# One hybrid layer step: adaptive norms, short convolution, state-space scan, MLP

A Trainium2 kernel in Tile, and a series of changes to it. Each change is traced through the code, then its result is given.

The kernel streams a list `wins` of weight windows: `load_w` fetches a weight tile, `split_w` turns it into high and low `F32R` parts, and `product` accumulates three matmul terms per k-tile in a PSUM `mm` tile of two banks (window 2 uses two `aux` tiles instead). From window 2 on, a window with an evac function has its product evacuated at the start of the next window (windows 0 and 1 are evacuated just before the loop), and side work (convolution, scan, norms, sample state) is queued with `at(q, w, ...)` under the key `4 * w + q` and run after quarter `q` of window `w`. Activations live in one `act` tag of 63 SBUF slots, and short PSUM results live in four `aux` slots. The scan for head pair `j` runs as `scan_w`, `scan_m`, `scan1`, `scan2` and `scan3`, which hand tiles to each other through `scan[j]`. Accesses to one tile are ordered as the code issues them, so the hook order decides which value a later step reads.

## The inputs

The reference program's inputs, by name, type and shape:

~~~text
x_prompt: float32 [1, 512, 1024]
x_sample: float32 [8, 1, 1024]
c_prompt: float32 [1, 1024]
c_sample: float32 [8, 1024]
state_shortconv: float32 [1, 8, 2, 1024]
state_ssm_conv: float32 [1, 8, 3, 3072]
state_ssm: float32 [1, 8, 32, 64, 128]
w_ada: float32 [1, 1024, 6144]
b_ada: float32 [1, 6144]
norm1_g: float32 [1, 1024]
w_in: float32 [1, 1024, 10272]
conv_a_w: float32 [1, 3, 1024]
w_a_out: float32 [1, 1024, 1024]
conv_b_w: float32 [1, 4, 3072]
conv_b_b: float32 [1, 3072]
dt_bias: float32 [1, 32]
a_log: float32 [1, 32]
d_skip: float32 [1, 32]
ssm_norm_g: float32 [1, 2048]
w_b_out: float32 [1, 2048, 1024]
w_o: float32 [1, 1024, 1024]
norm2_g: float32 [1, 1024]
w_mlp1: float32 [1, 1024, 4096]
w_mlp2: float32 [1, 4096, 1024]
norm_f_g: float32 [1024]
~~~

## The kernel

This version passes the check below.

~~~python
from contextlib import ExitStack
import concourse.bass as bass
import concourse.tile as tile
from concourse import mybir
from concourse._compat import with_exitstack
from concourse.masks import make_identity, make_upper_triangular
F32 = mybir.dt.float32
F32R = mybir.dt.float32r
BF16 = mybir.dt.bfloat16
AF = mybir.ActivationFunctionType
ALU = mybir.AluOpType
AX = mybir.AxisListType
PSUM = bass.MemoryType.PSUM
DRAM = bass.MemoryType.DRAM
P = 128
D = 1024
KT = D // P
NP = 512
NS = 8
T = NP + NS
TH = T // 2
NC = NP // P
NPAIR = 16
NXB = 24
NFF = 32
SLOT = 532
NSLOT = 63
EPS = 1e-6
C_B, C_C, C_H, C_Z, C_X = 0, 1024, 2048, 3072, 5120
C_DT, C_GA, C_GB = 8192, 8224, 9248
@with_exitstack
def tile_hybrid_step(
    ctx: ExitStack,
    tc: tile.TileContext,
    x_prompt, x_sample, c_prompt, c_sample, state_shortconv, state_ssm_conv, state_ssm,
    w_ada, b_ada, norm1_g, w_in, conv_a_w, w_a_out, conv_b_w, conv_b_b, dt_bias, a_log,
    d_skip, ssm_norm_g, w_b_out, w_o, norm2_g, w_mlp1, w_mlp2, norm_f_g,
    y_prompt, y_sample, nsc_prompt, nbc_prompt, nss_prompt, nsc_sample, nbc_sample, nss_sample,
):
    nc = tc.nc
    x_prompt, x_sample = x_prompt[0], x_sample.rearrange("b l d -> (b l) d")
    w_ada, w_in, w_a_out, w_b_out = w_ada[0], w_in[0], w_a_out[0], w_b_out[0]
    w_o, w_mlp1, w_mlp2 = w_o[0], w_mlp1[0], w_mlp2[0]
    V, S, G, PE, SY = nc.vector, nc.scalar, nc.gpsimd, nc.tensor, nc.sync
    cp = ctx.enter_context(tc.tile_pool(name="cp", bufs=1))
    wp = ctx.enter_context(tc.tile_pool(name="wp", bufs=3))
    ap = ctx.enter_context(tc.tile_pool(name="ap", bufs=NSLOT))
    sp = ctx.enter_context(tc.tile_pool(name="sp", bufs=4))
    pp = ctx.enter_context(tc.tile_pool(name="pp", bufs=2, space=PSUM))
    dp = ctx.enter_context(tc.tile_pool(name="dp", bufs=1, space=DRAM))
    ctx.enter_context(tc.manual_schedule(engines={
        mybir.EngineType.PE, mybir.EngineType.Activation, mybir.EngineType.DVE, mybir.EngineType.SP,
        mybir.EngineType.Pool}))
    uid = [0]
    def nm(s):
        uid[0] += 1
        return f"{s}_{uid[0]}"
    def const(shape, name, dtype=F32):
        return cp.tile(shape, dtype, name=name, tag=name)
    def act(name, dtype=F32):
        return ap.tile([P, SLOT], dtype, name=nm(name), tag="act", bufs=NSLOT)
    def pre(name):
        return ap.tile([P, SLOT], F32, name=nm(name), tag="pre", bufs=3)
    def small(shape, name):
        return sp.tile(shape, F32, name=nm(name), tag="small", bufs=4)
    def aux(name):
        return pp.tile([P, 512], F32, name=nm(name), tag="aux", bufs=4)
    def mmtile(name):
        return pp.tile([P, 2, 512], F32, name=nm(name), tag="mm", bufs=2)
    def halves(ap_):
        return ap_.rearrange("p (h c) -> p h c", h=2)
    def chunks(ap_):
        return ap_.rearrange("p (c q) -> p c q", c=NC)
    def tt(out, in0, in1, op):
        V.tensor_tensor(out=out, in0=in0, in1=in1, op=op)
    def stt(out, in0, scalar, in1, op0=ALU.mult, op1=ALU.add):
        V.scalar_tensor_tensor(out=out, in0=in0, scalar=scalar, in1=in1, op0=op0, op1=op1)
    def ts_(out, in0, s1, s2=None, op0=ALU.mult, op1=ALU.add):
        if s2 is None:
            V.tensor_scalar(out=out, in0=in0, scalar1=s1, scalar2=None, op0=op0)
        else:
            V.tensor_scalar(out=out, in0=in0, scalar1=s1, scalar2=s2, op0=op0, op1=op1)
    def a_copy(out, in_, func=AF.Copy, **kw):
        S.activation(out=out, in_=in_, func=func, **kw)
    def mm(out, lhsT, rhs, start=True, stop=True):
        PE.matmul(out, lhsT=lhsT, rhs=rhs, start=start, stop=stop)
    xa = {}
    def load_xa(c, h):
        xa[c, h] = t = act("xa")
        src = x_prompt[c * P:(c + 1) * P] if c < NC else x_sample
        SY.dma_start(out=t[0:P if c < NC else NS, 0:512], in_=src[:, h * 512:(h + 1) * 512])
    for c in range(2):
        load_xa(c, 0)
    cl = wp.tile([P, KT, 256], F32, name="cl", tag="w", bufs=3).rearrange("p k n -> p (k n)")
    SY.dma_start(out=cl[0:1, 0:D], in_=c_prompt)
    SY.dma_start(out=cl[1:9, 0:D], in_=c_sample)
    for c, h in ((2, 0), (3, 0), (4, 0), (4, 1), (0, 1), (1, 1), (2, 1), (3, 1)):
        load_xa(c, h)
    ident = const([P, P], "ident")
    make_identity(nc, ident)
    cT = const([P, KT, 32], "cT")
    ssq = const([P, 5, 2], "ssq")
    G.memset(cT, 0.0)
    G.memset(ssq, 1.0)
    pw0, pw1, pw2 = act("pw"), act("pw"), act("pw")
    p1, p2, sta, stb = pw0[:, 0:P], pw0[:, P:2 * P], pw2[:, 0:P], pw2[:, P:2 * P]
    r0 = 0
    P1 = {}
    for keys, src, n in ((("b_ada",), b_ada[0].rearrange("(n p) -> n p", p=P), 48),
                         (("n1",), norm1_g[0].rearrange("(n p) -> n p", p=P), 8),
                         (("cbb",), conv_b_b[0].rearrange("(n p) -> n p", p=P), 24),
                         (("ca0", "ca1", "ca2"), conv_a_w[0].rearrange("k (n p) -> (k n) p", p=P), 8),
                         (("n2",), norm2_g[0].rearrange("(n p) -> n p", p=P), 8),
                         (("ng",), ssm_norm_g[0].rearrange("(n p) -> n p", p=P), 16)):
        G.dma_start(out=p1[r0:r0 + n * len(keys), :], in_=src)
        for key in keys:
            P1[key] = r0
            r0 += n
    G.dma_start(out=p2[0:96, :], in_=conv_b_w[0].rearrange("k (n p) -> (k n) p", p=P))
    ones = const([P, P], "ones")
    G.memset(ones, 1.0)
    tri = const([P, P], "tri")
    make_upper_triangular(nc, tri, val=1.0, diag=True)
    wdt = act("wdt")[:, 0:256].rearrange("p (k n) -> p k n", n=32)
    G.dma_start(out=wdt, in_=w_in[:, C_DT:C_DT + 32].rearrange("(k p) n -> p k n", p=P))
    bc_rows = state_ssm_conv[0].rearrange("b k (t p) -> (b k t) p", p=P)
    G.dma_start(out=pw1[:, 0:384].rearrange("r (g p) -> r g p", p=P),
                in_=bc_rows[0:384].rearrange("(g r) p -> r g p", r=P))
    G.dma_start(out=pw1[0:120, 384:512], in_=bc_rows[384:504])
    G.dma_start(out=stb[0:72, :], in_=bc_rows[504:576])
    G.dma_start(out=sta, in_=state_shortconv[0].rearrange("b k (t p) -> (b k t) p", p=P))
    bias_h = const([P, 32], "bias_h")
    G.dma_start(out=bias_h, in_=dt_bias.partition_broadcast(P).rearrange("q o h -> q (o h)"))
    alog_h = const([P, 32], "alog_h")
    G.dma_start(out=alog_h, in_=a_log.partition_broadcast(P).rearrange("q o h -> q (o h)"))
    dsk_h = const([P, 32], "dsk_h")
    G.dma_start(out=dsk_h, in_=d_skip.partition_broadcast(P).rearrange("q o h -> q (o h)"))
    dtt = const([P, 5, 32], "dtt")
    G.memset(dtt, 0.0)
    ssf = const([P, 5, KT], "ssf")
    G.memset(ssf, 1.0)
    wd = [act("wd", F32R)[:, 0:512].rearrange("p (k n) -> p k n", n=P) for _ in range(2)]
    for i in range(2):
        G.memset(wd[i].bitcast(F32), 0.0)
    mod = {}
    def load_ada(prms, blk):
        out = []
        for prm in prms:
            c0 = D * prm + 256 * blk
            for i in range(2):
                half = []
                for kh in range(2):
                    t = act("wa")
                    v = t[:, 0:512].rearrange("p (k n) -> p k n", n=P)
                    SY.dma_start(out=v, in_=w_ada[512 * kh:512 * kh + 512, c0 + i * P:c0 + (i + 1) * P]
                                 .rearrange("(k p) n -> p k n", p=P))
                    half.append(v)
                out.append(half)
        return out
    def ada_block(wt, prms, blk, gkey=None):
        ps = aux("pada")
        for k in range(KT):
            for j in range(4):
                mm(ps[32 * j:32 * j + 32, 0:P], cT[:, k, :], wt[j][k // 4][:, k % 4, :], k == 0, k == KT - 1)
        ms = sp.tile([P, P], F32, name=nm("ms"), tag="ms", bufs=2)
        a_copy(ms, ps[:, 0:P])
        def rest():
            ps2 = aux("padt")
            PE.transpose(ps2[:, 0:P], ms, ident)
            view = ps2[:, 0:P].rearrange("p (j r) -> p j r", j=4)
            for i, prm in enumerate(prms):
                m = const([P, 2, 9], f"mod_{prm}_{blk}")
                tt(m, view[:, 2 * i:2 * i + 2, 0:9],
                   par("b_ada", 8 * prm + 2 * blk, 2).unsqueeze(2).to_broadcast([P, 2, 9]), ALU.add)
                if gkey and prm in (1, 4):
                    stt(m, m, 1.0, par(gkey, 2 * blk, 2).unsqueeze(2).to_broadcast([P, 2, 9]), ALU.add, ALU.mult)
                mod[prm, blk] = m
        return rest
    def mp(prm, k):
        return mod[prm, k // 2][:, k % 2, 0:1]
    def msm(prm, k):
        return mod[prm, k // 2][:, k % 2, 1:9]
    wins, tiles, splits = [], {}, {}
    hooks, mid, end = {}, 1, 3
    mats = {"in": w_in, "a": w_a_out, "b": w_b_out, "o": w_o, "m1": w_mlp1, "m2": w_mlp2}
    def win(mat, r0, c0, i, xs, evac=None, first=True, last=True, n1=TH):
        wins.append(((mat, r0, c0), i, xs, evac, first, last, n1))
    def load_w(key):
        if key not in tiles:
            mat, r0, c0 = key
            t = wp.tile([P, KT, 256], F32, name=nm("wt"), tag="w", bufs=3)
            SY.dma_start(out=t, in_=mats[mat][r0:r0 + D, c0:c0 + 256].rearrange("(k p) n -> p k n", p=P))
            tiles[key] = t
    def split_w(n):
        key, i = wins[n][0:2]
        src = tiles[key][:, :, i * P:(i + 1) * P]
        hi = wp.tile([P, KT, P], F32R, name=nm("wh"), tag="wh", bufs=3)
        lo = wp.tile([P, KT, P], F32R, name=nm("wl"), tag="wl", bufs=3)
        a_copy(hi, src)
        (G if n < 3 else V).tensor_tensor(out=lo, in0=src, in1=hi.bitcast(F32), op=ALU.subtract)
        splits[n] = (hi, lo)
    def half(ps, h):
        return ps[h] if isinstance(ps, list) else ps[:, h, :]
    def product(ps, n, ks):
        hi, lo = splits[n]
        xs, first, last, n1 = wins[n][2](), *wins[n][4:7]
        for k in ks:
            xh, xl = xs[k]
            for i, (w_, x_) in enumerate(((hi, xh), (hi, xl), (lo, xh))):
                for h in range(2):
                    nh = n1 if h else TH
                    mm(half(ps, h)[:, 0:nh], w_[:, k, :], x_[:, h * TH:h * TH + nh],
                       first and k == 0 and i == 0, last and k == KT - 1 and i == 2)
    def split(v, n=T):
        hi = act("hi", F32R)
        lo = act("lo", F32R)
        a_copy(hi[:, 0:n], v[:, 0:n])
        tt(lo[:, 0:n], v[:, 0:n], hi.bitcast(F32)[:, 0:n], ALU.subtract)
        return hi, lo
    def at(q, w, fn, *args):
        hooks.setdefault(4 * w + q, []).append((fn, args))
    def run(w, q):
        while 4 * w + q in hooks:
            for fn, args in hooks.pop(4 * w + q):
                fn(*args)
    rst = const([P, 11, NXB], "rst")
    xs_all = const([P, NS, NPAIR], "xs_all")
    bexp = const([P, NS, NPAIR], "bexp")
    cexp = const([P, NS, NPAIR], "cexp")
    szs = const([P, NPAIR, NS], "szs")
    mst = const([P, 10, KT], "mst")
    xbc, szt = {}, {}
    ct, btok, cbm = {}, {}, {}
    ys = [None] * NPAIR
    def xbc_evac(ps, w, t):
        raw, cv = act("raw"), act("cv")
        views = ([(halves(raw[:, 0:T]), halves(cv[:, 0:T]), ps[:, :, 0:TH])] if not isinstance(ps, list) else
                 [(raw[:, h * TH:(h + 1) * TH], cv[:, h * TH:(h + 1) * TH], ps[h][:, 0:TH]) for h in range(2)])
        for r_, c_, p_ in views:
            a_copy(r_, p_)
            a_copy(c_, p_, AF.Identity, scale=par2[:, 72 + t:73 + t], bias=par("cbb", t))
        for k in (2, 1, 0):
            stt(cv[:, 3 - k:NP], raw[:, 0:NP - 3 + k], par2[:, 24 * k + t:24 * k + t + 1], cv[:, 3 - k:NP])
        V.tensor_copy(out=rst[:, :, t], in_=raw[:, NP - 3:T])
        xbc[t] = cv
        def finish():
            stt(cv[:, NP:T], raw[:, NP:T], par2[:, 72 + t:73 + t], pb[:, t, :])
            a_copy(cv[:, 0:T], cv[:, 0:T], AF.Silu)
            if t < 16:
                V.tensor_copy(out=xs_all[:, :, t], in_=cv[:, NP:T])
            else:
                g, dst = t % 4, bexp if t < 20 else cexp
                V.tensor_copy(out=dst[:, :, 4 * g:4 * g + 4], in_=cv[:, NP:T].unsqueeze(2).to_broadcast([P, NS, 4]))
        at(end, w + 1, finish)
        if t < 16:
            for d, f in ((3, scan1), (4, scan2), (5, scan3)):
                at(mid, w + d, f, t)
        elif t >= 20:
            at(mid, w + 2, bc_group, t - 20)
    def bc_group(g):
        bt, ct_ = xbc.pop(16 + g), xbc.pop(20 + g)
        pt, pcb = aux("pbt"), aux("pcb")
        for c in range(NC):
            cs = slice(c * P, (c + 1) * P)
            PE.transpose(pt[:, cs], bt[:, cs], ident)
            mm(pcb[:, cs], bt[:, cs], ct_[:, cs])
        btok[g], cbm[g], ct[g] = act("btok"), act("cbm"), ct_
        a_copy(btok[g][:, 0:NP], pt)
        a_copy(cbm[g][:, 0:NP], pcb)
    scan = {}
    def scan_w(j):
        st = scan[j] = {}
        pab = [aux("pab") for _ in range(2)]
        for h in range(2):
            mm(pab[h], selb[:, 2 * j + h:2 * j + h + 1].to_broadcast([96, P]), at3)
        e2 = st["e2"] = act("e2")
        segs = st["seg"] = [act("seg") for _ in range(2)]
        for h in range(2):
            hd, rows, sv = 2 * j + h, slice(64 * h, 64 * h + 64), chunks(segs[h][:, 0:NP])
            tt(sv, chunks(pab[h]), acs[:, :, hd:hd + 1].to_broadcast([P, NC, P]), ALU.subtract)
            G.affine_select(out=sv, in_=sv, pattern=[[0, NC], [1, P]], compare_op=ALU.is_ge, fill=-1e30,
                            base=0, channel_multiplier=-1)
            a_copy(e2[rows, 0:384], pab[h][rows, P:NP], AF.Exp)
        for h in range(2):
            a_copy(segs[h][:, 0:NP], segs[h][:, 0:NP], AF.Exp)
        at(mid, cur[0] + 1, scan_m, j)
    def scan_m(j):
        for seg in scan[j]["seg"]:
            tt(seg[:, 0:NP], seg[:, 0:NP], cbm[j // 4][:, 0:NP], ALU.mult)
    def scan1(j):
        hv, xT_, st = slice(2 * j, 2 * j + 2), xbc[j], scan[j]
        ptx = aux("ptx")
        for c in range(NC):
            PE.transpose(ptx[:, c * P:(c + 1) * P], xT_[:, c * P:(c + 1) * P], ident)
        pv = ptx.rearrange("p (c h e) -> p c h e", c=NC, h=2)
        for key, f in (("xdec", dd), ("xdt", dtt)):
            st[key] = act(key)
            tt(st[key][:, 0:NP].rearrange("p (c h e) -> p c h e", c=NC, h=2), pv,
               f[:, 0:NC, hv].unsqueeze(3).to_broadcast([P, NC, 2, 64]), ALU.mult)
    def scan2(j):
        g, st = j // 4, scan[j]
        pst = aux("pst")
        for c in range(NC):
            cs = slice(c * P, (c + 1) * P)
            mm(pst[:, cs], btok[g][:, cs], st["xdec"][:, cs])
        hc = st["hc"] = act("hc")
        a_copy(hc[:, 0:P], pst[:, 0:P])
        for c in range(1, NC):
            for h in range(2):
                a = c * P + h * 64
                stt(hc[:, a:a + 64], hc[:, a - P:a - P + 64], cd[:, c, 2 * j + h:2 * j + h + 1], pst[:, a:a + 64])
    def scan3(j):
        g, st, xT_, sz = j // 4, scan.pop(j), xbc.pop(j), szt.pop(j)
        hc, e2 = st["hc"], st["e2"]
        pyd, pyo = aux("pyd"), aux("pyo")
        for c in range(NC):
            cs = slice(c * P, (c + 1) * P)
            for h in range(2):
                mm(pyd[64 * h:64 * h + 64, cs], st["xdt"][:, c * P + 64 * h:c * P + 64 * h + 64], st["seg"][h][:, cs])
        for c in range(1, NC):
            cs = slice(c * P, (c + 1) * P)
            mm(pyo[:, cs], hc[:, (c - 1) * P:c * P], ct[g][:, cs])
        PE.transpose(pyo[:, 0:P], hc[:, 3 * P:4 * P], ident)
        y = act("y")
        stt(y[:, 0:NP], xT_[:, 0:NP], dcol[:, j:j + 1], pyd)
        tt(e2[:, 0:384], pyo[:, P:NP], e2[:, 0:384], ALU.mult)
        hf = sp.tile([P, P], F32, name=nm("hf"), tag="hf", bufs=2)
        a_copy(hf, pyo[:, 0:P])
        tt(y[:, P:NP], y[:, P:NP], e2[:, 0:384], ALU.add)
        tt(y[:, 0:NP], y[:, 0:NP], sz[:, 0:NP], ALU.mult)
        ys[j] = y
        at(end, cur[0] + 1, lambda: SY.dma_start(
            out=nss_prompt[0, 0, 2 * j:2 * j + 2].rearrange("h p n -> (h p) n"), in_=hf))
    def z_evac(ps, w, j):
        t = act("sz")
        a_copy(halves(t[:, 0:T]), ps[:, :, 0:TH], AF.Silu)
        V.tensor_copy(out=szs[:, j, :], in_=t[:, NP:T])
        szt[j] = t
    cg, acv, ya, yah = {}, {}, {}, []
    def ac_evac(ps, w, k):
        cg[k] = act("cg")
        a_copy(halves(cg[k][:, 0:T]), ps[:, :, 0:TH])
    def ah_evac(ps, w, k):
        m, cv = act("m"), act("acv")
        tt(halves(m[:, 0:T]), ps[:, :, 0:TH], halves(cg.pop(k)[:, 0:T]), ALU.mult)
        acv[k] = cv
        def finish():
            a_copy(cv[:, 0:NP], m[:, 0:NP], AF.Copy, scale=par("ca2", k))
            for kk in (1, 0):
                stt(cv[:, 2 - kk:NP], m[:, 0:NP - 2 + kk], par(f"ca{kk}", k), cv[:, 2 - kk:NP])
            stt(cv[:, NP:T], m[:, NP:T], par("ca2", k), pa[:, k, :])
            V.tensor_copy(out=mst[:, :, k], in_=m[:, NP - 2:T])
        at(end, w + 1, finish)
    def ab_evac(ps, w, k):
        t = ya[k] = acv.pop(k)
        tt(halves(t[:, 0:T]), ps[:, :, 0:TH], halves(t[:, 0:T]), ALU.mult)
    smp = {}
    st_in = state_ssm[0].rearrange("b (j h) p n -> (b j) (h p n)", h=2)
    st_out = nss_sample[0].rearrange("b (j h) p n -> (b j) (h p n)", h=2)
    def sample_prep():
        swk = act("swk")
        smp["x"], smp["b"], smp["c"], smp["y"] = (swk[:, i * P:(i + 1) * P] for i in range(4))
        smp["dec"] = const([P, 2], "sdec")
        a_copy(smp["dec"], sdt[:, 1, :], AF.Exp)
        pq = aux("pq")
        for i, t in enumerate((xs_all, bexp, cexp)):
            PE.transpose(pq[:, i * P:(i + 1) * P], t.rearrange("p b j -> p (b j)"), ident)
        for h in range(2):
            ts_(smp["x"][:, h * 64:(h + 1) * 64], pq[:, h * 64:(h + 1) * 64], sdt[:, 0, h:h + 1])
        V.tensor_copy(out=smp["b"], in_=pq[:, P:2 * P])
        V.tensor_copy(out=smp["c"], in_=pq[:, 2 * P:3 * P])
    def sample_load(q):
        smp[q] = pre("hn")
        SY.dma_start(out=smp[q][:, 0:512], in_=st_in[:, q * 512:(q + 1) * 512])
    def sample_slice(q):
        hn, t1 = smp.pop(q), act("t1")
        v3 = lambda t: t[:, 0:512].rearrange("p (e n) -> p e n", n=P)
        tt(v3(t1), smp["x"][:, 4 * q:4 * q + 4].unsqueeze(2).to_broadcast([P, 4, P]),
           smp["b"].unsqueeze(1).to_broadcast([P, 4, P]), ALU.mult)
        stt(hn[:, 0:512], hn[:, 0:512], smp["dec"][:, q // 16:q // 16 + 1], t1[:, 0:512])
        tt(v3(t1), v3(hn), smp["c"].unsqueeze(1).to_broadcast([P, 4, P]), ALU.mult)
        V.tensor_reduce(out=smp["y"][:, 4 * q:4 * q + 4], in_=v3(t1), op=ALU.add, axis=AX.X)
        at(end, cur[0] + 1, lambda: SY.dma_start(out=st_out[:, q * 512:(q + 1) * 512], in_=hn[:, 0:512]))
    def sample_out():
        pys = aux("pys")
        PE.transpose(pys[:, 0:P], smp["y"], ident)
        yss, yq = (act("yss")[:, 0:P].rearrange("p (b j) -> p b j", j=NPAIR) for _ in range(2))
        tt(yss, xs_all, dcol.unsqueeze(1).to_broadcast([P, NS, NPAIR]), ALU.mult)
        tt(yss, yss, pys[:, 0:P].rearrange("p (b j) -> p b j", j=NPAIR), ALU.add)
        tt(yss, yss, szs.rearrange("p j b -> p b j"), ALU.mult)
        tt(yq, yss, yss, ALU.mult)
        ysq = small([P, 4, NS], "ysq")
        V.tensor_reduce(out=ysq, in_=yq.rearrange("p b (g j) -> p g b j", g=4), op=ALU.add, axis=AX.X)
        for g in range(4):
            V.tensor_copy(out=grp[g][:, NP:T], in_=ysq[:, g, :])
        for j in range(NPAIR):
            V.tensor_copy(out=ys[j][:, NP:T], in_=yss[:, :, j])
    def conv_states(t0):
        stg = act("stg")
        V.tensor_copy(out=stg[:, 0:88].rearrange("p (r t) -> p r t", t=8), in_=rst[:, :, t0:t0 + 8])
        pr = aux("pr")
        PE.transpose(pr[0:88, 0:P], stg[:, 0:88], ident)
        rt = act("rt")
        a_copy(rt[0:88, 0:P], pr[0:88, 0:P])
        def out():
            for r in range(11):
                dst = nbc_prompt[0, 0, r] if r < 3 else nbc_sample[0, r - 3, 2]
                SY.dma_start(out=dst[t0 * P:(t0 + 8) * P].rearrange("(t p) -> t p", p=P),
                             in_=rt[r * 8:r * 8 + 8, 0:P])
        at(end, cur[0] + 1, out)
    def conv_states_a():
        pr = aux("pr")
        PE.transpose(pr[0:80, 0:P], mst.rearrange("p r t -> p (r t)"), ident)
        rt = act("rt")
        a_copy(rt[0:80, 0:P], pr[0:80, 0:P])
        def out():
            for r in range(10):
                dst = nsc_prompt[0, 0, r] if r < 2 else nsc_sample[0, r - 2, 1]
                SY.dma_start(out=dst.rearrange("(t p) -> t p", p=P), in_=rt[r * 8:r * 8 + 8, 0:P])
            SY.dma_start(out=nbc_sample[0, :, 0:2, :], in_=state_ssm_conv[0, :, 1:3, :])
            SY.dma_start(out=nsc_sample[0, :, 0:1, :], in_=state_shortconv[0, :, 1:2, :])
        at(end, cur[0] + 1, out)
    def rstd_small(v, n, inv, r):
        q = small([P, n], "q")
        ts_(v, v, inv, EPS)
        a_copy(r, v, AF.Sqrt)
        V.reciprocal(out=r, in_=r)
        tt(q, r, r, ALU.mult)
        tt(q, q, v, ALU.mult)
        ts_(q, q, -0.5, 1.5)
        tt(r, r, q, ALU.mult)
    def rstd_rows(sqs, inv, r):
        n, pq, v = len(sqs), aux("pq"), small([P, 5 * len(sqs)], "v")
        V.memset(v, 1.0)
        for i, sq in enumerate(sqs):
            for c in range(5):
                m = P if c < NC else NS
                mm(pq[0:m, c * n + i:c * n + i + 1], sq[:, c * P:c * P + m], ones[:, 0:1])
        V.tensor_copy(out=v[:, 0:NC * n], in_=pq[:, 0:NC * n])
        V.tensor_copy(out=v[0:NS, NC * n:5 * n], in_=pq[0:NS, NC * n:5 * n])
        rstd_small(v, 5 * n, inv, r)
    def spread(r, n, i, out):
        prb, prs = aux("prb"), aux("prs")
        for c in range(NC):
            mm(prb[:, c * P:(c + 1) * P], r[:, c * n + i:c * n + i + 1].to_broadcast([P, P]), ident)
        mm(prs[:, 0:NS], r[0:NS, NC * n + i:NC * n + i + 1].to_broadcast([NS, P]), ident[0:NS, 0:NS])
        a_copy(out[:, 0:NP], prb)
        V.tensor_copy(out=out[:, NP:T], in_=prs[:, 0:NS])
    def add_square(acc, t, first, n=T):
        d = acc if first else act("sqt")
        a_copy(d[:, 0:n], t[:, 0:n], AF.Square)
        if not first:
            tt(acc[:, 0:n], acc[:, 0:n], d[:, 0:n], ALU.add)
    grp = {}
    yn = [None] * NPAIR
    def norm_a(g, i):
        if i == 0:
            grp[g] = act("sq")
        for j in (4 * g + 2 * i, 4 * g + 2 * i + 1):
            add_square(grp[g], ys[j], j == 4 * g, NP)
    rn = const([P, 20], "rn")
    def norm_r():
        rstd_rows([grp[g] for g in range(4)], 1.0 / 512, rn)
    def norm_b(g):
        grp[g] = act("rb")
        spread(rn, 4, g, grp[g])
    def norm_c(g, i):
        for j in (4 * g + 2 * i, 4 * g + 2 * i + 1):
            y = ys[j]
            stt(y[:, 0:T], y[:, 0:T], par("ng", j), grp[g][:, 0:T], ALU.mult, ALU.mult)
            yn[j] = split(y)
    ma, gate, mg = {}, {}, []
    gscr = dp.tile([16, P, T], F32, name="gscr", tag="gscr")
    def g_evac(ps, w, k):
        sg = act("sg")
        a_copy(halves(sg[:, 0:T]), ps[:, :, 0:TH], AF.Sigmoid)
        at(end, w + 1, lambda: SY.dma_start(out=gscr[k], in_=sg[:, 0:T]))
    def load_gate(k):
        gate[k] = pre("sgr")
        SY.dma_start(out=gate[k][:, 0:T], in_=gscr[k])
    def ao_evac(ps, w, k):
        ma[k] = act("ma")
        tt(halves(ma[k][:, 0:T]), ps[:, :, 0:TH], halves(gate.pop(k)[:, 0:T]), ALU.mult)
    def bo_evac(ps, w, k):
        s = act("s")
        tt(halves(s[:, 0:T]), ps[:, :, 0:TH], halves(gate.pop(8 + k)[:, 0:T]), ALU.mult)
        tt(s[:, 0:T], s[:, 0:T], ma.pop(k)[:, 0:T], ALU.add)
        mg.append(split(s))
    x2, u2 = [], []
    sq2 = {}
    def residual(x_, xo, ps, prm, o):
        t = small([P, NS], "rs")
        tt(t, ps[:, 1, NP - TH:TH], msm(prm, o), ALU.mult)
        tt(t, t, xo[:, NP:T], ALU.add)
        stt(halves(x_[:, 0:T]), ps[:, :, 0:TH], mp(prm, o), halves(xo[:, 0:T]))
        V.tensor_copy(out=x_[:, NP:T], in_=t)
    xrs = {}
    def load_x(k):
        xrs[k] = pre("xr")
        SY.dma_start(out=xrs[k][:, 0:T], in_=xscr[k])
    def wo_evac(ps, w, k):
        x_ = act("x2")
        residual(x_, xrs.pop(k), ps, 2, k)
        x2.append(x_)
        v = act("v2")
        ts_(v[:, 0:NP], x_[:, 0:NP], mp(4, k))
        tt(v[:, NP:T], x_[:, NP:T], msm(4, k), ALU.mult)
        V.tensor_copy(out=v[:, T:T + 9], in_=mod[3, k // 2][:, k % 2, :])
        V.memset(v[:, T + 9:SLOT], 0.0)
        u2.append(split(v, SLOT))
        if k == 0:
            sq2[0] = act("sq")
        add_square(sq2[0], x_, k == 0)
    rx = const([P, 5], "rx")
    def rstd2():
        rstd_rows([sq2[0]], 1.0 / D, rx)
        sq2[1] = act("rb")
        spread(rx, 1, 0, sq2[1])
    hm = []
    def m1_evac(ps, w):
        sh, r = small([P, 9], "sh"), act("relu")
        tt(halves(r[:, 0:T]), ps[:, :, 0:TH], halves(sq2[1][:, 0:T]), ALU.mult)
        V.tensor_copy(out=sh, in_=ps[:, 1, TH:TH + 9])
        tt(r[:, NP:T], r[:, NP:T], sh[:, 1:9], ALU.add)
        a_copy(r[:, 0:NP], r[:, 0:NP], AF.Relu, bias=sh[:, 0:1])
        a_copy(r[:, NP:T], r[:, NP:T], AF.Relu)
        tt(r[:, 0:T], r[:, 0:T], r[:, 0:T], ALU.mult)
        hm.append(split(r))
    gbc = []
    def load_g():
        for h in range(2):
            gbc.append(pre("gbc"))
            SY.dma_start(out=gbc[h][:, 0:512], in_=norm_f_g[h * 512:(h + 1) * 512].partition_broadcast(P))
    yo = [[None, None] for _ in range(5)]
    def m2_evac(ps, w, o, half):
        residual(x2[o], x2[o], ps, 5, o)
        if half:
            if o < KT - 1:
                at(mid, w + 1, finish_tile, o)
            else:
                finish_tile(o)
    def finish_tile(o):
        h, i = o // 4, o % 4
        if i == 0:
            for c in range(5):
                yo[c][h] = act("yo")
        pt, pts = aux("pt"), aux("pts")
        for c in range(NC):
            PE.transpose(pt[:, c * P:(c + 1) * P], x2[o][:, c * P:(c + 1) * P], ident)
        PE.transpose(pts[0:NS, 0:P], x2[o][:, NP:T], ident)
        junk_ = act("junk")
        for c in range(5):
            n = P if c < NC else NS
            src = pt[:, c * P:(c + 1) * P] if c < NC else pts[0:NS, 0:P]
            a_copy(junk_[0:n, 0:P], src, AF.Square, accum_out=ssf[0:n, c, o:o + 1])
            tt(yo[c][h][0:n, i * P:(i + 1) * P], src, gbc[h][0:n, i * P:(i + 1) * P], ALU.mult)
    u = []
    U = lambda: u
    def in_pair(c0, evac, *keys):
        for i in range(2):
            win("in", 0, c0, i, U, lambda ps, w, i=i: evac(ps, w, keys[i]))
    def bc_pairs(g):
        in_pair(C_X + 2048 + g * P, xbc_evac, 16 + g, 17 + g)
        in_pair(C_X + 2560 + g * P, xbc_evac, 20 + g, 21 + g)
    for i in range(8):
        if i % 4 == 0:
            bc_pairs(i // 2)
        for e, table in enumerate((mid, end)):
            at(table, len(wins) + 3, scan_w, 2 * i + e)
        in_pair(C_X + 256 * i, xbc_evac, 2 * i, 2 * i + 1)
        in_pair(C_Z + 256 * i, z_evac, 2 * i, 2 * i + 1)
    W_A = len(wins)
    for q in range(4):
        for c0, evac in ((C_C, ac_evac), (C_H, ah_evac), (C_B, ab_evac)):
            in_pair(c0 + 256 * q, evac, 2 * q, 2 * q + 1)
    W_GA = len(wins)
    for q in range(4):
        in_pair(C_GA + 256 * q, g_evac, 2 * q, 2 * q + 1)
    W_GB = len(wins)
    for q in range(4):
        in_pair(C_GB + 256 * q, g_evac, 8 + 2 * q, 9 + 2 * q)
    W_AO = len(wins)
    for k in range(KT):
        win("a", 0, 256 * (k // 2), k % 2, lambda: yah, lambda ps, w, k=k: ao_evac(ps, w, k))
    W_BO = len(wins)
    for k in range(KT):
        for a in range(2):
            win("b", D * a, 256 * (k // 2), k % 2, lambda a=a: yn[8 * a:8 * a + 8],
                (lambda ps, w, k=k: bo_evac(ps, w, k)) if a else None, a == 0, a == 1)
    W_WO = len(wins)
    for k in range(KT):
        win("o", 0, 256 * (k // 2), k % 2, lambda: mg, lambda ps, w, k=k: wo_evac(ps, w, k))
    W_M = len(wins)
    for hf_ in range(2):
        for q in range(16):
            win("m1", 0, 2048 * hf_ + 256 * (q // 2), q % 2, lambda: u2, m1_evac, n1=SLOT - TH)
        for k in range(KT):
            for a in range(2):
                win("m2", 2048 * hf_ + D * a, 256 * (k // 2), k % 2, lambda a=a, h=hf_: hm[16 * h + 8 * a:16 * h + 8 * a + 8],
                    (lambda ps, w, k=k, h=hf_: m2_evac(ps, w, k, h)) if a else None, a == 0, a == 1)
    NW = len(wins)
    def split_ya(k):
        yah.append(split(ya.pop(k)))
    ada_w = {}
    def ada_load(prms, k):
        ada_w[prms, k] = []
        for prm in prms:
            for i in range(2):
                t = act("wa")
                SY.dma_start(out=t[:, 0:512], in_=w_ada[k * P:(k + 1) * P, D * prm + 512 * i:D * prm + 512 * i + 512])
                ada_w[prms, k].append(t)
    def ada_step(prms, k):
        if k == 0:
            ada_w[prms] = aux("pada")
        ps = ada_w[prms]
        for j, t in enumerate(ada_w.pop((prms, k))):
            mm(ps[32 * j:32 * j + 32, :], cT[:, k, :], t[:, 0:512], k == 0, k == KT - 1)
        if k == KT - 1:
            ms = act("ms")
            a_copy(ms[:, 0:512], ps)
            at(mid, cur[0] + 1, ada_finish, prms, ms)
    def ada_finish(prms, ms):
        ps = aux("padt")
        for s4 in range(4):
            PE.transpose(ps[:, s4 * P:(s4 + 1) * P], ms[:, s4 * P:(s4 + 1) * P], ident)
        view = ps.rearrange("p (s j r) -> p j s r", s=4, j=4)
        for i, prm in enumerate(prms):
            m = const([P, KT, 9], f"mod_{prm}")
            tt(m.rearrange("p (j s) r -> p j s r", s=4), view[:, 2 * i:2 * i + 2, :, 0:9],
               par("b_ada", 8 * prm, 8).rearrange("p (j s) -> p j s", s=4).unsqueeze(3).to_broadcast([P, 2, 4, 9]),
               ALU.add)
            if prm == 4:
                stt(m, m, 1.0, par("n2", 0, 8).unsqueeze(2).to_broadcast([P, KT, 9]), ALU.add, ALU.mult)
            for b in range(4):
                mod[prm, b] = m[:, 2 * b:2 * b + 2, :]
    for d, prms in ((2, (2, 4)), (12, (3, 5))):
        for k in range(KT):
            at(end, W_A + d + k - 2, ada_load, prms, k)
            at(mid, W_A + d + k, ada_step, prms, k)
    at(mid, W_A + 1, sample_prep)
    for q in range(32):
        w = W_A + 2 + q
        at(end, w - 1, sample_load, q)
        at(end, w, sample_slice, q)
    W_S = W_A + 2 + 32
    at(mid, W_S, sample_out)
    for i in range(3):
        at(mid, W_GA + 2 * i + 2, conv_states, 8 * i)
    at(mid, W_AO, conv_states_a)
    for k in range(KT):
        at(end, W_GB + k - 1, split_ya, k)
        at(end, W_AO + k - 2, load_gate, k)
        at(end, W_BO + 2 * k - 1, load_gate, 8 + k)
    for g, w in enumerate((W_GB + 4, W_GB + 7, W_AO + 2, W_AO + 4)):
        for i in range(2):
            at(end, W_GA + 2 * g + i, norm_a, g, i)
            at(end, w + i, norm_c, g, i)
        at(mid, w, norm_b, g)
    at(mid, W_GB + 3, norm_r)
    for k in range(KT):
        at(end, W_WO - 2 + k, load_x, k)
    at(mid, W_M, rstd2)
    at(end, W_M + 4, load_g)
    cur = [0]
    firsts = {}
    for n, wn in enumerate(wins):
        firsts.setdefault(wn[0], n)
    load_order = sorted(firsts, key=lambda k: firsts[k])
    state = {"load": 0, "split": 0}
    def loads_to(n):
        while state["load"] < len(load_order) and firsts[load_order[state["load"]]] <= n:
            load_w(load_order[state["load"]])
            state["load"] += 1
    def splits_to(n):
        while state["split"] < NW and state["split"] <= n:
            split_w(state["split"])
            state["split"] += 1
    A1 = (0, 1)
    loads_to(0)
    ada_w[A1, 0] = load_ada(A1, 0)
    ada_w[A1, 1] = load_ada(A1, 1)
    loads_to(2)
    for b in (2, 3):
        ada_w[A1, b] = load_ada(A1, b)
    loads_to(4)
    dmy = const([P, 1], "dmy")
    junk = pre("junk")
    def x_square(c, h):
        n = P if c < NC else NS
        a_copy(junk[0:n, 0:512], xa[c, h][0:n, 0:512], AF.Square, accum_out=ssq[0:n, c, h:h + 1])
    a_copy(dmy, ident[:, 0:1], AF.Silu)
    for c in range(2):
        x_square(c, 0)
    a_copy(cl[0:9, 0:D], cl[0:9, 0:D], AF.Silu)
    a_copy(dmy, ident[:, 0:1], AF.Sqrt)
    for c, h in ((2, 0), (3, 0), (4, 0), (4, 1), (0, 1), (1, 1), (2, 1), (3, 1)):
        x_square(c, h)
    xT = []
    def x_tile(k):
        px = aux("px")
        for c in range(NC):
            PE.transpose(px[:, c * P:(c + 1) * P], xa[c, k // 4][:, (k % 4) * P:(k % 4 + 1) * P], ident)
        xT.append(act("xT"))
        V.tensor_copy(out=xT[k][:, 0:NP], in_=px)
    par1 = const([P, P], "par1")
    par2 = const([P, 96], "par2")
    xss = const([P, KT, NS], "xss")
    for k in range(4):
        x_tile(k)
    pc = aux("pc")
    for k in range(KT):
        PE.transpose(pc[:, k * 32:k * 32 + 9], cl[0:9, k * P:(k + 1) * P], ident[0:9, 0:9])
    V.tensor_copy(out=cT[:, :, 0:9], in_=pc[:, 0:256].rearrange("p (k r) -> p k r", r=32)[:, :, 0:9])
    pxs = aux("pxs")
    for k in range(KT):
        PE.transpose(pxs[:, k * NS:(k + 1) * NS], xa[4, k // 4][0:NS, (k % 4) * P:(k % 4 + 1) * P],
                     ident[0:NS, 0:NS])
    V.tensor_copy(out=xss, in_=pxs[:, 0:KT * NS].rearrange("p (k n) -> p k n", n=NS))
    for k in range(4, 6):
        x_tile(k)
    def par(key, i, n=1):
        return par1[:, P1[key] + i:P1[key] + i + n]
    ssum = const([P, 5], "ssum")
    tt(ssum, ssq[:, :, 0], ssq[:, :, 1], ALU.add)
    rst1 = const([P, 5], "rst1")
    rstd_small(ssum, 5, 1.0 / D, rst1)
    for k in range(6, KT):
        x_tile(k)
    prb, prs = aux("prb"), aux("prs")
    for c in range(NC):
        mm(prb[:, c * P:(c + 1) * P], rst1[:, c:c + 1].to_broadcast([P, P]), ident)
    mm(prs[:, 0:NS], rst1[0:NS, 4:5].to_broadcast([NS, P]), ident[0:NS, 0:NS])
    rb1 = act("rb1")
    xns = const([P, KT, NS], "xns")
    V.tensor_copy(out=rb1[:, 0:NP], in_=prb)
    tt(xns, xss, prs[:, 0:NS].unsqueeze(1).to_broadcast([P, KT, NS]), ALU.mult)
    for k in range(KT):
        V.tensor_copy(out=xT[k][:, NP:T], in_=xss[:, k, :])
    sel = const([96, 32], "sel")
    selb = const([96, 32], "selb", BF16)
    for q in range(3):
        V.tensor_copy(out=sel[32 * q:32 * q + 32, :], in_=ident[32 * q:32 * q + 32, 32 * q:32 * q + 32])
    V.tensor_copy(out=selb, in_=sel)
    ppar = aux("ppar")
    PE.transpose(ppar[:, 0:P], p1, ident)
    PE.transpose(ppar[:, P:P + 96], p2[0:96, :], ident[0:96, 0:96])
    V.tensor_copy(out=par1, in_=ppar[:, 0:P])
    V.tensor_copy(out=par2, in_=ppar[:, P:P + 96])
    def make_u(b):
        us = small([P, 2, NS], "us")
        tt(us, xns[:, 2 * b:2 * b + 2, :], mod[1, b][:, :, 1:9], ALU.mult)
        tt(us, us, mod[0, b][:, :, 1:9], ALU.add)
        vs = []
        for i in range(2):
            k = 2 * b + i
            v, hi = act("v"), act("hi", F32R)
            stt(v[:, 0:NP], xT[k][:, 0:NP], mp(1, k), rb1[:, 0:NP], ALU.mult, ALU.mult)
            a_copy(hi[:, 0:NP], v[:, 0:NP], AF.Identity, bias=mp(0, k))
            a_copy(hi[:, NP:T], us[:, i, :])
            vs.append((v, hi))
        for i in range(2):
            v, hi = vs[i]
            lo = act("lo", F32R)
            stt(lo[:, 0:NP], v[:, 0:NP], mp(0, 2 * b + i), hi.bitcast(F32)[:, 0:NP], ALU.add, ALU.subtract)
            tt(lo[:, NP:T], us[:, i, :], hi.bitcast(F32)[:, NP:T], ALU.subtract)
            u.append((hi, lo))
    pb = const([P, NXB, NS], "pb")
    pa = const([P, KT, NS], "pa")
    def cached_rows():
        ps, ps1 = aux("pcs"), aux("pcs")
        for g in range(4):
            n = P if g < 3 else 120
            PE.transpose(ps[:, g * P:g * P + n], pw1[0:n, g * P:(g + 1) * P], ident[0:n, 0:n])
        PE.transpose(ps1[:, 0:72], stb[0:72, :], ident[0:72, 0:72])
        PE.transpose(ps1[:, P:2 * P], sta, ident)
        v7 = ps[:, 0:504].rearrange("p (b k t) -> p b k t", k=3, t=NXB)
        v1 = ps1[:, 0:72].rearrange("p (b k t) -> p b k t", b=1, k=3)
        va = ps1[:, P:2 * P].rearrange("p (b k t) -> p b k t", k=2, t=KT)
        pbv, pav = pb.rearrange("p t b -> p b t"), pa.rearrange("p t b -> p b t")
        tmp = act("pbt")[:, 0:NXB * NS].rearrange("p (b t) -> p b t", t=NXB)
        for k in range(3):
            w_ = par2[:, 24 * k:24 * k + 24].unsqueeze(1)
            dst = tmp if k else pbv
            tt(dst[:, 0:7, :], v7[:, :, k, :], w_.to_broadcast([P, 7, NXB]), ALU.mult)
            tt(dst[:, 7:8, :], v1[:, :, k, :], w_, ALU.mult)
            if k:
                tt(pbv, pbv, tmp, ALU.add)
        tt(pbv, pbv, par("cbb", 0, 24).unsqueeze(1).to_broadcast([P, NS, NXB]), ALU.add)
        tmp = tmp[:, :, 0:KT]
        for k in range(2):
            tt(tmp if k else pav, va[:, :, k, :], par(f"ca{k}", 0, 8).unsqueeze(1).to_broadcast([P, NS, KT]), ALU.mult)
        tt(pav, pav, tmp, ALU.add)
    xscr = dp.tile([KT, P, T], F32, name="xscr", tag="xscr")
    start_ps = [mmtile("ps"), mmtile("ps"), [aux("ps") for _ in range(2)]]
    def start_product(n, b):
        product(start_ps[n], n, (2 * b, 2 * b + 1))
    def start_u(b, n):
        splits_to(n)
        ada_block(ada_w.pop((A1, b)), A1, b, "n1")()
        make_u(b)
    def keep_warm(n):
        pw = aux("pw")
        for _ in range(n):
            mm(pw[:, 0:P], ident, ident)
    start_u(0, 1)
    keep_warm(8)
    for n in range(2):
        start_product(n, 0)
    start_u(1, 2)
    start_product(2, 0)
    for n in range(2):
        start_product(n, 1)
    start_u(2, 2)
    start_product(2, 1)
    start_u(3, 2)
    for n in range(3):
        start_product(n, 2)
    cached_rows()
    for n in range(3):
        start_product(n, 3)
    for k in range(KT):
        SY.dma_start(out=xscr[k], in_=xT[k][:, 0:T])
    for i in range(2):
        src = wdt[:, 4 * i:4 * i + 4, :]
        a_copy(wd[i][:, :, 0:32], src)
        tt(wd[i][:, :, 32:64], src, wd[i].bitcast(F32)[:, :, 0:32], ALU.subtract)
    pdt = [aux("pdt") for _ in range(2)]
    for k in range(KT):
        for i in range(2):
            for h in range(2):
                mm(pdt[h][:, 0:TH], wd[k // 4][:, k % 4, :], u[k][i][:, h * TH:(h + 1) * TH],
                   k == 0 and i == 0, k == KT - 1 and i == 1)
    dcol = const([P, NPAIR], "dcol")
    V.tensor_copy(out=dcol[0:64, :], in_=dsk_h[0:64, 0:32:2])
    V.tensor_copy(out=dcol[64:P, :], in_=dsk_h[64:P, 1:32:2])
    NH = 160
    dtf = dtt.rearrange("p c h -> p (c h)")
    da = const([P, 5, 32], "da")
    acs = const([P, NC, 32], "acs")
    dd = const([P, NC, 32], "dd")
    cd = const([P, NC, 32], "cd")
    at3 = const([96, 512], "at3", BF16)
    sdt = const([P, 2, 2], "sdt")
    dsb = act("dsb")
    def dt_a():
        for h in range(2):
            a_copy(dsb[0:64, h * TH:(h + 1) * TH], pdt[h][0:64, 0:TH])
    def dt_b():
        pdd = aux("pdd")
        for c in range(5):
            n = P if c < NC else NS
            mm(pdd[0:n, c * 32:(c + 1) * 32], dsb[0:64, c * P:c * P + n], sel[0:64, :])
        tt(dtt[:, 0:NC, :], pdd[:, 0:P].rearrange("p (c h) -> p c h", h=32),
           bias_h.unsqueeze(1).to_broadcast([P, NC, 32]), ALU.add)
        tt(dtt[0:NS, NC, :], pdd[0:NS, P:NH], bias_h[0:NS, :], ALU.add)
        sm = act("sm")
        e_, s_, q_ = (sm[:, i * NH:(i + 1) * NH] for i in range(3))
        na = const([P, 32], "na")
        smp["na"], smp["e"] = na, e_
        a_copy(e_, dtf, AF.Abs)
        a_copy(e_, e_, AF.Exp, scale=-1.0)
        a_copy(na, alog_h, AF.Exp)
        ts_(s_, e_, 1.0, 2.0)
        V.reciprocal(out=s_, in_=s_)
        ts_(na, na, -1.0)
        gt = G.tensor_tensor
        gt(out=s_, in0=s_, in1=e_, op=ALU.mult)
        gt(out=q_, in0=s_, in1=s_, op=ALU.mult)
        G.tensor_scalar(out=e_, in0=q_, scalar1=2.0 / 17, scalar2=2.0 / 15, op0=ALU.mult, op1=ALU.add)
        for d in (13, 11, 9, 7, 5, 3, 1):
            gt(out=e_, in0=e_, in1=q_, op=ALU.mult)
            G.tensor_scalar(out=e_, in0=e_, scalar1=2.0 / d, scalar2=None, op0=ALU.add)
        gt(out=e_, in0=e_, in1=s_, op=ALU.mult)
    def dt_b2():
        na, e_ = smp.pop("na"), smp.pop("e")
        stt(dtf, dtf, 0.0, e_, ALU.max, ALU.add)
        tt(da, dtt, na.unsqueeze(1).to_broadcast([P, 5, 32]), ALU.mult)
        da3 = act("da3")[:, 0:384].rearrange("p (c r h) -> p c r h", r=3, h=32)
        V.tensor_copy(out=da3, in_=da[:, 0:NC, :].unsqueeze(2).to_broadcast([P, NC, 3, 32]))
        smp["da3"] = da3
        dscr = dp.tile([2, NS, 32], F32, name="dscr", tag="dscr")
        SY.dma_start(out=dscr[0], in_=dtt[0:NS, NC, :])
        SY.dma_start(out=dscr[1], in_=da[0:NS, NC, :])
        for i in range(2):
            SY.dma_start(out=sdt[:, i, :], in_=dscr[i].rearrange("b (j h) -> (b j) h", h=2))
    def dt_c():
        pac, pat3 = aux("pac"), aux("pat3")
        da_ = da[:, 0:NC, :].rearrange("p c h -> p (c h)")
        mm(pac[:, 0:P], tri, da_)
        mm(pac[:, P:2 * P], ones, da_)
        da3 = smp.pop("da3")
        for c in range(NC):
            mm(pat3[0:96, c * P:(c + 1) * P], da3[:, c].rearrange("p r h -> p (r h)"), tri)
        acf, ddf = acs.rearrange("p c h -> p (c h)"), dd.rearrange("p c h -> p (c h)")
        a_copy(acf, pac[:, 0:P])
        tt(ddf, pac[:, P:2 * P], acf, ALU.subtract)
        a_copy(ddf, ddf, AF.Exp)
        tt(ddf, ddf, dtf[:, 0:P], ALU.mult)
        a_copy(cd.rearrange("p c h -> p (c h)"), pac[:, P:2 * P], AF.Exp)
        a0, a1 = (act("a3")[0:96, 0:512] for _ in range(2))
        b0, b1 = (ap.tile([96, 512], BF16, name=nm("b3"), tag="act", bufs=NSLOT) for _ in range(2))
        a_copy(b0, pat3[0:96, :])
        tt(a0, pat3[0:96, :], b0, ALU.subtract)
        a_copy(b1, a0)
        tt(a1, a0, b1, ALU.subtract)
        V.tensor_copy(out=at3[0:32, :], in_=b0[0:32, :])
        V.tensor_copy(out=at3[32:64, :], in_=b1[32:64, :])
        V.tensor_copy(out=at3[64:96, :], in_=a1[64:96, :])
    at(mid, 3, dt_b)
    at(end, 4, dt_b2)
    at(mid, 5, dt_c)
    ps_of = dict(enumerate(start_ps))
    for n in range(2):
        wins[n][3](ps_of.pop(n), n)
        splits_to(3 + n)
    dt_a()
    for n in range(3, NW):
        cur[0] = n
        loads_to(n + 6)
        if wins[n - 1][3]:
            wins[n - 1][3](ps_of.pop(n - 1), n - 1)
        splits_to(n + 2)
        ps_of[n] = mmtile("ps") if wins[n][4] else ps_of.pop(n - 1)
        for q in range(4):
            product(ps_of[n], n, (2 * q, 2 * q + 1))
            for w in ([2, 3] if n == 3 and q == mid else [1, 2, 3] if n == 3 and q == end else [n]):
                run(w, q)
    cur[0] = NW
    wins[NW - 1][3](ps_of.pop(NW - 1), NW - 1)
    for q in range(4):
        run(NW, q)
    V.tensor_reduce(out=ssum, in_=ssf, op=ALU.add, axis=AX.X)
    rf = const([P, 5], "rf")
    rstd_small(ssum, 5, 1.0 / D, rf)
    for c in range(5):
        n = P if c < NC else NS
        for h in range(2):
            t = yo[c][h][0:n, 0:512]
            if h == 0:
                ts_(t, t, rf[0:n, c:c + 1])
            else:
                a_copy(t, t, AF.Copy, scale=rf[0:n, c:c + 1])
            dst = y_prompt[0, c * P:(c + 1) * P] if c < NC else y_sample.rearrange("b l d -> (b l) d")
            (SY if h == 0 else S).dma_start(out=dst[:, h * 512:(h + 1) * 512], in_=t)
_INS = ['x_prompt', 'x_sample', 'c_prompt', 'c_sample', 'state_shortconv', 'state_ssm_conv', 'state_ssm',
        'w_ada', 'b_ada', 'norm1_g', 'w_in', 'conv_a_w', 'w_a_out', 'conv_b_w', 'conv_b_b', 'dt_bias', 'a_log',
        'd_skip', 'ssm_norm_g', 'w_b_out', 'w_o', 'norm2_g', 'w_mlp1', 'w_mlp2', 'norm_f_g']
_OUTS = [((1, 512, 1024), 'float32'), ((8, 1, 1024), 'float32'), ((1, 1, 2, 1024), 'float32'),
         ((1, 1, 3, 3072), 'float32'), ((1, 1, 32, 64, 128), 'float32'), ((1, 8, 2, 1024), 'float32'),
         ((1, 8, 3, 3072), 'float32'), ((1, 8, 32, 64, 128), 'float32')]
def kernel(**inputs):
    import numpy as _np
    import concourse.bacc as _bacc
    import concourse.tile as _tile
    from concourse import mybir as _mybir
    from concourse.bass_utils import run_bass_kernel_spmd as _run
    nc = _bacc.Bacc("TRN2", target_bir_lowering=False, num_devices=1)
    arrays, args = {}, []
    for name in _INS:
        a = _np.ascontiguousarray(inputs[name])
        arrays[f"in_{name}_dram"] = a
        args.append(nc.dram_tensor(f"in_{name}_dram", a.shape, _mybir.dt.from_np(a.dtype), kind="ExternalInput").ap())
    for i, (shape, dtype) in enumerate(_OUTS):
        dt = _mybir.dt.from_np(_np.dtype(dtype))
        args.append(nc.dram_tensor(f"out_{i}_dram", shape, dt, kind="ExternalOutput").ap())
    with _tile.TileContext(nc) as tc:
        tile_hybrid_step(tc, *args)
    r = _run(nc, [arrays], core_ids=[0])
    return tuple(r.results[0][f"out_{i}_dram"] for i in range(len(_OUTS)))
~~~

## The check

Each version is built for the chip and then run in the instruction-level simulator with its race detector on. The run must end, and the outputs must be finite and agree with the reference within bounds. A version can fail by a data race (a PSUM bank conflict among them), a semaphore race, a deadlock, NaN or inf, wrong values, a read of memory that it has not written, or a refusal by the build. The simulator fills memory that was never written with NaN and refuses most reads of bytes that still belong to an earlier tile. Tile gives a tile its slot at its first write; tiles of one tag take their slots in the order in which the code first writes them, while other ready work may be reordered; a deadlock over slots is found when the kernel is built.

## Change 1, to the kernel above

~~~diff
--- before.py
+++ after.py
@@ -26,6 +26,8 @@
 SLOT = 532
 NSLOT = 63
 EPS = 1e-6
+PLAN = {"silu": (7, 11), "decay": (13, 15), "mask": (17, 17), "tok": (13, 17), "state": (17, 21), "out": (21, 25),
+        "bc_silu": 7, "bc": 9}
 C_B, C_C, C_H, C_Z, C_X = 0, 1024, 2048, 3072, 5120
 C_DT, C_GA, C_GB = 8192, 8224, 9248
 @with_exitstack
@@ -251,12 +253,14 @@
             else:
                 g, dst = t % 4, bexp if t < 20 else cexp
                 V.tensor_copy(out=dst[:, :, 4 * g:4 * g + 4], in_=cv[:, NP:T].unsqueeze(2).to_broadcast([P, NS, 4]))
-        at(end, w + 1, finish)
         if t < 16:
-            for d, f in ((3, scan1), (4, scan2), (5, scan3)):
-                at(mid, w + d, f, t)
-        elif t >= 20:
-            at(mid, w + 2, bc_group, t - 20)
+            e = t % 2
+            for key, f, args in (("silu", finish, ()), ("tok", scan1, (t,)), ("state", scan2, (t,)), ("out", scan3, (t,))):
+                at(PLAN[key][e], w - e, f, *args)
+        else:
+            at(PLAN["bc_silu"], w, finish)
+            if t >= 20:
+                at(PLAN["bc"], w, bc_group, t - 20)
     def bc_group(g):
         bt, ct_ = xbc.pop(16 + g), xbc.pop(20 + g)
         pt, pcb = aux("pbt"), aux("pcb")
@@ -283,7 +287,6 @@
             a_copy(e2[rows, 0:384], pab[h][rows, P:NP], AF.Exp)
         for h in range(2):
             a_copy(segs[h][:, 0:NP], segs[h][:, 0:NP], AF.Exp)
-        at(mid, cur[0] + 1, scan_m, j)
     def scan_m(j):
         for seg in scan[j]["seg"]:
             tt(seg[:, 0:NP], seg[:, 0:NP], cbm[j // 4][:, 0:NP], ALU.mult)
@@ -512,8 +515,9 @@
             sq2[0] = act("sq")
         add_square(sq2[0], x_, k == 0)
     rx = const([P, 5], "rx")
-    def rstd2():
+    def norm2_r():
         rstd_rows([sq2[0]], 1.0 / D, rx)
+    def norm2_b():
         sq2[1] = act("rb")
         spread(rx, 1, 0, sq2[1])
     hm = []
@@ -565,8 +569,9 @@
     for i in range(8):
         if i % 4 == 0:
             bc_pairs(i // 2)
-        for e, table in enumerate((mid, end)):
-            at(table, len(wins) + 3, scan_w, 2 * i + e)
+        for e in range(2):
+            at(PLAN["decay"][e], len(wins), scan_w, 2 * i + e)
+            at(PLAN["mask"][e], len(wins), scan_m, 2 * i + e)
         in_pair(C_X + 256 * i, xbc_evac, 2 * i, 2 * i + 1)
         in_pair(C_Z + 256 * i, z_evac, 2 * i, 2 * i + 1)
     W_A = len(wins)
@@ -659,7 +664,8 @@
     at(mid, W_GB + 3, norm_r)
     for k in range(KT):
         at(end, W_WO - 2 + k, load_x, k)
-    at(mid, W_M, rstd2)
+    at(mid, W_M, norm2_r)
+    at(end, W_M, norm2_b)
     at(end, W_M + 4, load_g)
     cur = [0]
     firsts = {}
~~~

The change moves the queue positions of `finish`, `scan1`, `scan2`, `scan3`, `bc_group`, `scan_w` and `scan_m` into a `PLAN` table, queues `scan_m` before the run, and splits `rstd2` into `norm2_r` and `norm2_b`. Two things are to be checked: whether `scan_m(j)` runs after `scan_w(j)` and `bc_group(j // 4)` and before `scan3(j)`, and whether `norm2_b` fills `sq2[1]` before the first `m1_evac` reads it.

Let B be `len(wins)` when pair `i` is queued. `PLAN["decay"]` puts `scan_w` at keys 4B+13 and 4B+15, and `PLAN["mask"]` puts both `scan_m` calls at 4B+17. `bc_group` sits at 4w+9, and windows 2, 3, 22 and 23 give 17, 21, 97 and 101. The first masks of groups 0 to 3 have B = 4, 12, 24 and 32, so they run at 33, 65, 113 and 145. With `w - e` equal to B, `"silu"`, `"tok"` and `"state"` give 4w+7, 4w+13 and 4w+17 for either parity, the same keys as before, and `"out"` puts `scan3` at 4B+21 and 4B+25. `scan_w` no longer queues `scan_m`, so each `seg` is multiplied once, after both of its inputs exist and before `scan3` pops `scan[j]`.

`wo_evac` for k = 7 belongs to window `W_M` - 1 and is called at the start of window `W_M`, which completes `sq2[0]`. `norm2_r` then fills `rx` at 4·`W_M`+1, and `norm2_b` reads `rx` and fills `sq2[1]` at 4·`W_M`+3. The first `m1_evac` is called when n is `W_M` + 1, after that key, so it finds `sq2[1]` filled.

Verdict: it passes the check.

Result: the version passed the check.

## Change 2, on top of change 1

~~~diff
--- before.py
+++ after.py
@@ -287,6 +287,7 @@
             a_copy(e2[rows, 0:384], pab[h][rows, P:NP], AF.Exp)
         for h in range(2):
             a_copy(segs[h][:, 0:NP], segs[h][:, 0:NP], AF.Exp)
+        at(mid, cur[0] + 1, scan_m, j)
     def scan_m(j):
         for seg in scan[j]["seg"]:
             tt(seg[:, 0:NP], seg[:, 0:NP], cbm[j // 4][:, 0:NP], ALU.mult)
~~~

The change adds, at the end of `scan_w`, an `at` call that queues `scan_m` for `j` at `mid` of the next window. Two things are to be checked: whether `scan[j]` still exists whenever a queued `scan_m(j)` runs, and whether each `seg` tile is multiplied by `cbm[j // 4]` exactly once before `scan3(j)` reads it.

`scan3(j)` is the hook that does `scan.pop(j)`, and it sits at 4B+21 for even `j` and 4B+25 for odd `j`, with B the pair's first window. `PLAN["mask"]` queues `scan_m(j)` at 4B+17. The added line runs inside `scan_w`, which executes in window B+3 at keys 4B+13 and 4B+15. With `cur[0]` equal to B+3 it queues at 4(B+4)+1, which is again 4B+17. `scan[j]` therefore exists at every call.

The hook list at 4B+17 now holds `scan_m(j)` twice for each of the two heads pairs' `j`: one entry from `PLAN`, one from `scan_w`. The body `tt(seg[:, 0:NP], seg[:, 0:NP], cbm[j // 4][:, 0:NP], ALU.mult)` works in place, so the first call leaves the decay times `cbm` and the second leaves the decay times `cbm` squared.

`scan3(j)` feeds this `seg` to the matmuls into `pyd`, and `stt(y[:, 0:NP], ...)` adds `pyd` to the prompt columns of `y`. `hc` comes from `btok` and `xdec`, so the saved states stay right while `y_prompt` is wrong.

Verdict: it gives wrong values.

Result: the version gave wrong values.

~~~text
output 0 (1, 512, 1024): relative error 3.811e-01 (under 2e-2 is asked for); farthest at (0, 74, 567): 2.609327793121338 for -2.70243501663208
output 1 (8, 1, 1024): relative error 1.321e-06 (under 2e-2 is asked for); farthest at (2, 0, 399): -4.466771125793457 for -4.466779708862305
output 2 (1, 1, 2, 1024): relative error 7.735e-07 (under 2e-2 is asked for); farthest at (0, 0, 0, 965): -8.782661437988281 for -8.782654762268066
output 3 (1, 1, 3, 3072): relative error 5.430e-07 (under 2e-2 is asked for); farthest at (0, 0, 0, 1104): 2.649040937423706 for 2.6490437984466553
output 4 (1, 1, 32, 64, 128): relative error 7.319e-06 (under 2e-2 is asked for); farthest at (0, 0, 28, 40, 57): 0.9339794516563416 for 0.934012770652771
[cut]
~~~

## Change 3, on top of change 1

~~~diff
--- before.py
+++ after.py
@@ -569,9 +569,8 @@
     for i in range(8):
         if i % 4 == 0:
             bc_pairs(i // 2)
-        for e in range(2):
-            at(PLAN["decay"][e], len(wins), scan_w, 2 * i + e)
-            at(PLAN["mask"][e], len(wins), scan_m, 2 * i + e)
+        for e, table in enumerate((mid, end)):
+            at(table, len(wins) + 3, scan_w, 2 * i + e)
         in_pair(C_X + 256 * i, xbc_evac, 2 * i, 2 * i + 1)
         in_pair(C_Z + 256 * i, z_evac, 2 * i, 2 * i + 1)
     W_A = len(wins)
~~~

The change replaces the two `PLAN` calls that queue `scan_w` and `scan_m` for each pair with one call that queues `scan_w` at `mid` and `end` of window `len(wins) + 3`. Two things are to be checked: whether `scan_w(j)` creates `scan[j]` before `scan1(j)` uses it, and whether each `seg` is multiplied by `cbm[j // 4]` exactly once before `scan3(j)` reads it.

The new line queues `scan_w(2i)` at `mid` and `scan_w(2i+1)` at `end` of window B+3, where B is `len(wins)`: keys 4B+13 and 4B+15. Even `scan1` is also at 4B+13, but its entry is appended during evacuation, after the list was built, so `scan_w` runs first. Odd `scan1` is at 4B+17. `scan[j]` exists each time.

In the version it starts from, `scan_w` ends with the `AF.Exp` copies of `segs`, and `scan_m` is queued by one line, `at(PLAN["mask"][e], len(wins), scan_m, 2 * i + e)`. The diff deletes that line. The count of multiplications of each `seg` by `cbm[j // 4]` is thus 0: `bc_group` writes `cbm[g]`, and `seg` reaches `scan3(j)` holding only the exponential of the masked decay.

`scan3` multiplies `st["xdt"]` with that `seg` into `pyd`, so the within-chunk term lacks its product of the B and C rows. `pyd` goes into `y[:, 0:NP]`, and `y_prompt` gets wrong values; `hc` and the sample columns do not read `seg`.

Verdict: it gives wrong values.

Result: the version gave wrong values.

~~~text
output 0 (1, 512, 1024): relative error 8.319e-02 (under 2e-2 is asked for); farthest at (0, 132, 246): -1.5571790933609009 for -0.10897310823202133
output 1 (8, 1, 1024): relative error 1.321e-06 (under 2e-2 is asked for); farthest at (2, 0, 399): -4.466771125793457 for -4.466779708862305
output 2 (1, 1, 2, 1024): relative error 7.735e-07 (under 2e-2 is asked for); farthest at (0, 0, 0, 965): -8.782661437988281 for -8.782654762268066
output 3 (1, 1, 3, 3072): relative error 5.430e-07 (under 2e-2 is asked for); farthest at (0, 0, 0, 1104): 2.649040937423706 for 2.6490437984466553
output 4 (1, 1, 32, 64, 128): relative error 7.319e-06 (under 2e-2 is asked for); farthest at (0, 0, 28, 40, 57): 0.9339794516563416 for 0.934012770652771
[cut]
~~~
